# A change to a kernel

A Trainium2 kernel in Tile. Each change is traced through the code before it is run; then its result is given, and at the end why.

## The inputs

From the reference program:

~~~python
D_MODEL = 1024
BATCH = 1
SEQ = 256
DEPTH = 1
D_MIX = D_MODEL
D_S5 = D_MIX // 2
S5_GROUP = 16
N_S5_GROUPS = D_S5 // S5_GROUP
S5_STATE = 64
D_GDN = D_MIX - D_S5
GDN_HEAD_DIM = 128
N_GDN_HEADS = D_GDN // GDN_HEAD_DIM
CONV_WIDTH = 4
CHUNK = 64
D_IN = D_S5 + 4 * D_GDN + 2 * N_GDN_HEADS
N_EXPERT_GROUPS = 4
EXPERTS_PER_GROUP = 8
N_EXPERTS = N_EXPERT_GROUPS * EXPERTS_PER_GROUP
TOP_K_IN_GROUP = 2
D_EXPERT = D_MODEL // 4
N_MOD = 6
EPS = 1e-6
DEPTH_2 = 4
N_MIXERS = 3
N_A = (DEPTH_2 + 2) // 3
N_B = (DEPTH_2 + 1) // 3
N_C = DEPTH_2 // 3
D_FF = 2816
NEG_INF = -1e30
HEADS_A = 16
HEAD_DIM_A = D_MODEL // HEADS_A
LEFT_CHUNKS = 8
BAND = (LEFT_CHUNKS + 1) * CHUNK
REL_CLIP = 128
GMLP_CHUNK = 128
D_GATE = D_MODEL
GMLP_GROUPS = 8
GMLP_GROUP_DIM = D_GATE // GMLP_GROUPS
HEADS_C = 8
HEAD_DIM_C = D_MODEL // (2 * HEADS_C)
Q_BLOCK = 128
_drawn_inputs = setup_inputs
def setup_inputs(seed=0):
    out = dict(first_inputs(seed))
    for name, value in second_inputs(seed + 1).items():
        if name != "x":
            out[name + "_2"] = value
    return out
def setup_inputs(seed=0):
    import zlib
    import numpy as np
    out = dict(_drawn_inputs(seed))
    spreads = {}
    factors = {'norm1_g': 3.311,
     'lam_re': 64.0,
     's5_b_re': 4.045,
     's5_b_im': 2.887,
     's5_c_re': 3.217,
     's5_c_im': 3.653,
     'b_glu': 41.285,
     'gdn_norm_g': 3.7,
     'b_ln_g_2': 3.595,
     'b_ln_b_2': 3.162,
     'c_lambda_2': 2.888,
     'norm2_g': 5.974}
    for name, (base, spread) in spreads.items():
        noise = np.random.default_rng([zlib.crc32(name.encode()), seed]).standard_normal(out[name].shape)
        drawn = base * np.exp(spread * noise) if base else spread * noise
        out[name] = jnp.asarray(drawn.astype(out[name].dtype))
    for name, factor in factors.items():
        out[name] = (out[name] * factor).astype(out[name].dtype)
    return out
~~~

## The kernel

This version passes the check below. Parts that the changes do not touch are left out, as marked.

~~~python
import math
from contextlib import ExitStack
import concourse.bass as bass
import concourse.tile as tile
from concourse import mybir
F32 = mybir.dt.float32
F32R = mybir.dt.float32r
I32 = mybir.dt.int32
AF = mybir.ActivationFunctionType
OP = mybir.AluOpType
PSUM = bass.MemoryType.PSUM
DRAM = bass.MemoryType.DRAM
P = 128
D = 1024
KD = D // P
S = 256
NT = 2
EPS = 1e-6
D_FF = 2816
KF = D_FF // P
def view(ap, offset, dims):
    return bass.AP(tensor=ap.tensor, offset=ap.offset + offset, ap=[list(d) for d in dims])
class Net:
    def __init__(self, nc, tc, ctx):
# ... lines 25 to 32 stand in the diff
        nc.gpsimd.affine_select(out=ident, in_=ident, compare_op=OP.is_equal, fill=0.0, base=0,
                                pattern=[[-1, P]], channel_multiplier=1)
        self.ident = ident
# ... lines 36 to 40 left out
        self.mhalf = self.tile_k([P, 16], "mhalf")
        nc.gpsimd.memset(self.mhalf, -0.5)
    def tile_k(self, shape, name, dt=F32):
        return self.keep.tile(shape, dt, name=name)
    def stage(self, pool, raw, hi, lo):
        self.wp, self.nraw, self.nhi, self.nlo = pool, raw, hi, lo
    def unit(self, src, a):
        nc = self.nc
        raw = self.wp.tile([P, a, 2048 // a], F32, name="raw", bufs=self.nraw)
# ... lines 50 to 69 left out
    def mm3a(self, out, w, kk, cols, x, k, start, stop):
        nc = self.nc
        (xh, xl), (wh, wl) = x, w
        nc.tensor.matmul(out, wh[:, kk, cols], xh[:, k], start=start, stop=False)
        nc.tensor.matmul(out, wh[:, kk, cols], xl[:, k], start=False, stop=False)
        nc.tensor.matmul(out, wl[:, kk, cols], xh[:, k], start=False, stop=stop)
# ... lines 76 to 82 left out
    def split_T(self, hi, lo, k0, t, src, n, gain=None):
        nc = self.nc
        ts = slice(t * P, (t + 1) * P)
        p = self.pt.tile([P, n, P], F32, name="ptr")
        for j in range(n):
            nc.tensor.transpose(p[:, j], src[:, j * P:(j + 1) * P], self.ident)
        if gain is None:
            nc.scalar.activation(hi[:, k0:k0 + n, ts], p, AF.Copy)
            nc.vector.tensor_sub(lo[:, k0:k0 + n, ts], p, hi[:, k0:k0 + n, ts].bitcast(F32))
            return
        for j in range(n):
            g = gain[:, k0 + j:k0 + j + 1]
            nc.scalar.activation(hi[:, k0 + j, ts], p[:, j], AF.Copy, scale=g)
            nc.vector.scalar_tensor_tensor(lo[:, k0 + j, ts], p[:, j], g, hi[:, k0 + j, ts].bitcast(F32),
                                           op0=OP.mult, op1=OP.subtract)
class Blocks(Net):
    def pre(self, t, g, apply_r=False):
        nc, x = self.nc, self.x[t]
        ss = self.sm.tile([P, 1], F32, name="ss")
        nc.scalar.activation(self.junk, x, AF.Square, accum_out=ss)
        r = self.rstd(ss, D)
        if t == 0:
            self.xT = (self.actp.tile([P, KD, S], F32R, name="xTh"), self.actp.tile([P, KD, S], F32R, name="xTl"))
            self.r = {}
        self.r[t] = r
        src = x
# ... lines 109 to 116 left out
        ss = self.sm.tile([P, 2], F32, name="ss2")
# ... lines 118 to 128 left out
    def gain_cols_prep(self, ng):
        nc = self.nc
        self.gains = self.tile_k([P, 2, 96], "gains")
        for h in range(2):
            rows = self.keep.tile([96, P], F32, name="grows", bufs=1)
            nc.gpsimd.dma_start(rows, ng[2 * h:2 * h + 2].rearrange("l s (k n) -> (l s k) n", n=P))
            p = self.pt.tile([P, 96], F32, name="ptr")
            nc.tensor.transpose(p, rows, self.ident[0:96, 0:96])
            nc.vector.tensor_copy(self.gains[:, h], p)
# ... lines 138 to 140 left out
    def gain_rows(self, src, n=D, name="grow", bufs=2):
# ... lines 142 to 147 left out
    def chunk_B(self, us, t):
        p = self.ps.tile([P, 512], F32, name="acc")
        for k in range(KD):
            self.mm3(p, self.xT, k, t, us[k // 4], k % 4, slice(0, 512), k == 0, k == KD - 1)
        return p
    def chunk_A(self, us, j):
        p = self.ps.tile([P, 2, S], F32, name="acc")
        for i in range(2):
            c = slice((2 * j + i) * P, (2 * j + i + 1) * P)
            for k in range(KD):
                self.mm3a(p[:, i], us[k // 4], k % 4, c, self.xT, k, k == 0, k == KD - 1)
        return p
# ... lines 160 to 168 left out
    def out_proj(self, hT, nk, w, finish, tail=3):
        acc = [[self.ps.tile([P, 512], F32, name="acc") for n in range(2)] for t in range(NT)]
# ... lines 171 to 179 left out
        tail = min(tail, nu)
# ... lines 181 to 189 left out
    def big(self, i, shape, dt=F32):
        return self.actp.tile(shape, dt, name=f"b{i}")
# ... lines 192 to 198 left out
            p = self.pt.tile([P, 2, NT, P], F32, name="ptr")
# ... lines 200 to 222 left out
        s = self.ps.tile([P, 512], F32, name="acc")
# ... lines 224 to 239 left out
        tp = self.pt.tile([P, 384], F32, name="ptr")
# ... lines 241 to 270 left out
        qk = {}
# ... lines 272 to 281 left out
            o = self.work.tile([P, 2, S], F32, name="kT" if j else "qT", tag="t2", bufs=4)
# ... lines 283 to 299 left out
                o = self.ps.tile([P, S], F32, name="acc")
# ... lines 301 to 331 left out
            p = self.pt.tile([P, 4, P], F32, name="ptr")
# ... lines 333 to 355 left out
                p = self.ps.tile([P, 4, P], F32, name="acc")
# ... lines 357 to 365 left out
        N = 2 * D
# ... lines 367 to 400 left out
        qk, ob = {}, {}
# ... lines 402 to 404 left out
            o = self.work.tile([P, 2, S], F32, name="kT" if j else "qT", tag="t2", bufs=4)
# ... lines 406 to 412 left out
            o = [self.ps.tile([P, 2, P], F32, name="acc") for t in range(NT)]
# ... lines 414 to 440 left out
    def second_block(self, ins, done):
        I = ins
        nc = self.nc
        rbd = [self.rel_bias_prep(I["a_rel_bias_2"][j], j) for j in range(2)]
        ng = I["norm_g_2"]
# ... lines 446 to 477 left out
HALF = P
NPAIR = 16
class First(Blocks):
    def g2k(self, name, dt=F32, shape=(P, 4, P)):
        return self.f.tile(list(shape), dt, name=name, tag="g", bufs=self.ng)
# ... lines 483 to 485 left out
        p = self.pt.tile([P, n], F32, name="ptr")
# ... lines 487 to 505 left out
        self.ml = [m[:, 4 + l] for l in range(6)]
# ... lines 507 to 513 left out
        self.ones2 = f.tile([P, 2], F32, name="ones2")
# ... lines 515 to 517 left out
    def ada_rows(self, w, b, n0, lhs):
        nc = self.nc
        m = lhs(0).shape[1]
        p = self.ps.tile([m, 512], F32, name="acc")
        for h in range(2):
            raw = self.wp.tile([P, 4, 512], F32, name="raw", bufs=self.nraw)
            nc.sync.dma_start(raw, view(w, h * 512 * 6 * D + n0, [[6 * D, P], [P * 6 * D, 4], [1, 512]]))
# ... lines 525 to 531 stand in the diff
        self.modd = self.dram.tile([1, 4 * D], F32, name="modd")
        for n in range(8):
            p, bt = self.ada_rows(w, b, 2 * D + n * 512, lambda k: self.cact[:, k:k + 1])
            nc.vector.tensor_add(bt, bt, p)
            nc.gpsimd.dma_start(self.modd[:, n * 512:(n + 1) * 512], bt)
    def mod_row(self, i, c0, name, width=512):
        t = self.g2k(name, F32, (P, width))
        self.nc.gpsimd.dma_start(t, view(self.modd, i * D + c0, [[0, P], [1, width]]))
        return t
# ... lines 541 to 547 stand in the diff
        cb = [self.g2k("cb") for _ in range(2)]
        for h in range(2):
            nc.vector.tensor_copy(cb[h], self.cact[:, 4 * h:4 * h + 4].unsqueeze(2).to_broadcast([P, 4, P]))
        self.xT = (self.f.tile([P, KD, S], F32R, name="xTh"), self.f.tile([P, KD, S], F32R, name="xTl"))
        rs = []
        for t in range(NT):
            ss = self.sm.tile([P, 1], F32, name="ss")
            nc.scalar.activation(self.junk, self.x[t], AF.Square, accum_out=ss)
            rs.append(self.rstd(ss, D))
# ... lines 557 to 563 stand in the diff
            p, sh = self.ada_rows(I["w_ada"], I["b_ada"], c0, lambda k: cb[k // 4][:, k % 4])
            nc.vector.tensor_add(sh, sh, p)
            for t in range(NT):
                a = self.g2k("ain", F32, (P, 512))
                nc.vector.scalar_tensor_tensor(a, self.x[t][:, c0:c0 + 512], rs[t], gr, op0=OP.mult, op1=OP.mult)
                nc.vector.tensor_add(a, a, sh)
                self.split_T(*self.xT, 4 * h, t, a, 4)
    def s5_consts(self, I):
# ... lines 572 to 585 stand in the diff
        lr, li, step, th, a, rho, k, c, s, br, bi, fr, fi, t1, t2, den = [v[:, i] for i in range(16)]
        for i, dst in enumerate((lr, li, step)):
            self.rows_T(dst, lp[:, i])
        V, ec = nc.vector, self.ec
# ... lines 590 to 595 left out
        V.tensor_scalar(k, k, magic, None, op0=OP.add)
# ... lines 597 to 628 left out
        T = (f.tile([P, NPAIR, HALF], F32, name="tc"), f.tile([P, NPAIR, HALF], F32, name="ts"))
        nc.gpsimd.memset(T[0][:, :, 0:1], 1.0)
        nc.gpsimd.memset(T[1][:, :, 0:1], 0.0)
        n = 1
        while n < HALF:
            shp = [P, NPAIR, n]
            cb, sb = c.unsqueeze(2).to_broadcast(shp), s.unsqueeze(2).to_broadcast(shp)
            tt = f.tile([P, NPAIR, HALF // 2], F32, name="uT", bufs=1)[:, :, 0:n]
            src = [x[:, :, 0:n] for x in T]
            dst = [x[:, :, n:2 * n] for x in T]
            V.tensor_mul(dst[0], src[0], cb)
            V.tensor_mul(tt, src[1], sb)
            V.tensor_sub(dst[0], dst[0], tt)
            V.tensor_mul(dst[1], src[0], sb)
# ... lines 643 to 652 left out
            V.tensor_scalar(w[:, 1, :, i], s, 2.0 * i - 1.0, None, op0=OP.mult)
# ... lines 654 to 660 stand in the diff
            nc.gpsimd.memset(bc[i], 0.0)
            for h in range(2):
                r = slice(h * 64, h * 64 + 64)
# ... lines 664 to 670 left out
        for i in range(2):
            p = self.pt.tile([P, 4, P], F32, name="ptr")
            for q in range(4):
                nc.tensor.transpose(p[:, q], bc[i][:, 4 * q:4 * q + 4, :], self.ident)
            nc.scalar.activation(self.bT[:, :, i], p, AF.Copy)
        self.cT = f.tile([P, 3, 4, P], F32, name="cT")
        nc.gpsimd.memset(self.cT, 0.0)
# ... lines 678 to 684 stand in the diff
            for var, sign in (((0, 1.0), (1, -1.0)) if i == 0 else ((2, -1.0),)):
                for h in range(2):
                    r = slice(h * 64, h * 64 + 64)
                    sel = lambda z: z.rearrange("p q (j h n) -> p (q j) h n", h=2, n=16)[:, :, h]
                    nc.vector.tensor_scalar(sel(self.cT[r, var]), sel(p[r]), sign, None, op0=OP.mult)
    def s5(self, I):
        nc = self.nc
# ... lines 692 to 704 stand in the diff
                m = self.f.tile([P, 4, P], F32, name="s5m", bufs=2)
                n = self.f.tile([P, 4, P], F32, name="s5n", bufs=2)
                V.tensor_mul(m, p, cb)
# ... lines 708 to 710 left out
                rb = self.rho[:, j:j + 1].to_broadcast([P, P])
                for i in range(2):
                    V.tensor_tensor_scan(n[:, 2 * i], rb, m[:, 2 * i], 0.0, op0=OP.mult, op1=OP.add)
                cr = self.sm.tile([P, 2, 2], F32, name="carry")
                z = n[:, 0:3:2, P - 1]
                G = nc.gpsimd
# ... lines 717 to 728 stand in the diff
            for i in range(2):
                c = slice((2 * j + i) * P, (2 * j + i + 1) * P)
                for k in range(4):
                    self.mm3a(p[:, i], us, k, c, (yh, yl), k, k == 0, k == 3)
            for i in range(2):
                q = 2 * j + i
                s = self.g2k("sig", F32, (P, S))
                nc.scalar.activation(s, p[:, i], AF.Sigmoid, bias=self.pk[:, 52 + q:53 + q])
# ... lines 737 to 752 stand in the diff
        nc.vector.tensor_copy(ab, p8)
        p = self.pt.tile([P, NT, 8], F32, name="ptr")
        for t in range(NT):
            nc.tensor.transpose(p[:, t], ab[:, t * P:(t + 1) * P], self.ident[0:8, 0:8])
# ... lines 757 to 764 stand in the diff
        for t in range(NT):
            V.tensor_add(x[:, :, t], p[:, t, 0:4].rearrange("p (a c) -> p a c", a=2), dtb[:, :, t])
            V.tensor_copy(beta[:, :, t], p[:, t, 4:8].rearrange("p (a c) -> p a c", a=2))
        x, beta, al, ax, g, gc, tail, egc, tmp = map(fl, (x, beta, al, ax, g, gc, tail, egc, tmp))
# ... lines 769 to 771 left out
        V.scalar_tensor_tensor(ax, x, 0.0, ax, op0=OP.max, op1=OP.add)
        V.scalar_tensor_tensor(g, ax, -1.0, al, op0=OP.mult, op1=OP.mult)
        nc.scalar.activation(beta, beta, AF.Sigmoid)
        pg = self.pt.tile([P, 2, 8], F32, name="ptr")
# ... lines 776 to 782 left out
    def conv(self, p, i0, name):
        nc = self.nc
        a = self.g2k(name, F32, (P, 2, S))
        for h in range(2):
            w = [self.pk[:, 12 * j + i0 + h:12 * j + i0 + h + 1] for j in range(4)]
            nc.scalar.activation(a[:, h], p[:, h], AF.Copy, scale=w[3])
            for d in range(1, 4):
                nc.vector.scalar_tensor_tensor(a[:, h, d:], p[:, h, 0:S - d], w[3 - d], a[:, h, d:],
                                               op0=OP.mult, op1=OP.add)
        nc.scalar.activation(a, a, AF.Silu)
        return a
    def gdn_pair(self, hp, qT, kT, vT, sz):
# ... lines 795 to 812 stand in the diff
            A.activation(o, p, AF.Copy)
            return o
        def prod(lhs, rhs):
            p = bank()
            for i in range(4):
                T.matmul(p[:, i], lhs(i), rhs(i), start=True, stop=True)
            return p
        pk = head_T(kT)
        ssk = sm.tile([P, 4], F32, name="ssk")
        for i in range(4):
            A.activation(self.junk[:, 0:P], pk[:, i], AF.Square, accum_out=ssk[:, i:i + 1])
# ... lines 824 to 835 stand in the diff
            V.scalar_tensor_tensor(et[:, i], p[:, i], col["gc"][:, i:i + 1], self.mneg, op0=OP.subtract, op1=OP.add)
        A.activation(et, et, AF.Exp)
# ... lines 838 to 966 stand in the diff
    def moe_rows(self, I):
        nc = self.nc
        self.mrow = []
        for h in range(2):
            c0 = h * 512
            gr = self.g2k("g2r", F32, (P, 512))
# ... lines 973 to 981 left out
        ss = self.sm.tile([P, 1], F32, name="ss")
        nc.scalar.activation(self.junk, x, AF.Square, accum_out=ss)
# ... lines 984 to 992 left out
            p = self.pt.tile([P, 4, P], F32, name="ptr")
# ... lines 994 to 1002 left out
        nc.vector.tensor_tensor(o, v, m.to_broadcast([P, NT, n]), op=OP.is_equal)
# ... lines 1004 to 1006 left out
        nc.vector.tensor_tensor(o, o, w.to_broadcast([P, NT, n]), op=OP.is_equal)
        return m, o
    def moe_consts(self, I):
# ... lines 1010 to 1014 left out
        nc.gpsimd.iota(self.desc, pattern=[[-1, 8]], base=16, channel_multiplier=0,
                       allow_small_or_imprecise_dtypes=True)
# ... lines 1017 to 1023 stand in the diff
        self.before, self.ones = tri[:, 0], tri[:, 1]
    def route(self):
        nc, sm, V, A = self.nc, self.sm, self.nc.vector, self.nc.scalar
        X = mybir.AxisListType.X
        p = self.ps.tile([36, S], F32, name="acc")
# ... lines 1029 to 1032 left out
        p = self.pt.tile([P, NT, 36], F32, name="ptr")
# ... lines 1034 to 1038 left out
        m, og = self.first_max(gl, 4, self.desc[:, 0:4], "og")
# ... lines 1040 to 1042 left out
        pg = sm.tile([P, NT, 1], F32, name="pg", bufs=1)
        V.tensor_reduce(pg, e, axis=X, op=OP.add)
# ... lines 1045 to 1049 left out
        sel = sm.tile([P, NT, 8], F32, name="sel", bufs=1)
# ... lines 1051 to 1059 left out
        V.tensor_scalar(w1, w2, 1.0, None, op0=OP.add)
# ... lines 1061 to 1063 left out
        cw = sm.tile([P, NT, 8], F32, name="cw", bufs=1)
# ... lines 1065 to 1067 left out
        p = self.pt.tile([P, 3, 4], F32, name="ptr")
# ... lines 1069 to 1075 left out
        rk = sm.tile([P, NT], F32, name="rk1", bufs=1)
        V.tensor_reduce(rk, rank, axis=X, op=OP.add)
        cnt = sm.tile([P, 4], F32, name="cnt", bufs=1)
        V.tensor_copy(cnt, p[:, 2])
        self.og, self.cw, self.rk, self.cnt = og, cw, rk, cnt
        return self.gather([(g, 0.0) for g in range(NG)], "")
    def gather(self, passes, tag):
        nc, V, A = self.nc, self.nc.vector, self.nc.scalar
        n = len(passes)
        pg = self.f.tile([P, NT, n, P], F32R, name="uT")
        for t in range(NT):
            for i, (g, base) in enumerate(passes):
                if g is None:
                    V.tensor_scalar(pg[:, t, i], self.slot, base, self.rk[:, t:t + 1], op0=OP.add, op1=OP.is_equal)
                else:
                    V.tensor_scalar(pg[:, t, i], self.slot, self.rk[:, t:t + 1], self.og[:, t, g:g + 1],
                                    op0=OP.is_equal, op1=OP.mult)
        xg = []
        for part in range(2):
            x = []
            for k in range(KD):
                p = self.ps.tile([P, n * P], F32, name="acc")
                for t in range(NT):
                    nc.tensor.matmul(p, self.mi[part][:, t, k * P:(k + 1) * P], pg[:, t], start=t == 0, stop=t == 1)
                o = self.g2k("xg", F32R, (P, n * P))
                if k % 2:
                    V.tensor_copy(o, p)
                else:
                    A.activation(o, p, AF.Copy)
                x.append(o)
            xg.append(x)
        pf = pg.bitcast(F32)
        p = self.pt.tile([P, n, 8], F32, name="ptr")
        for i in range(n):
            for t in range(NT):
                nc.tensor.matmul(p[:, i], pf[:, t, i], self.cw[:, t], start=t == 0, stop=t == 1)
        cws = self.sm.tile([P, n, 8], F32, name="cws", bufs=1)
        V.tensor_copy(cws, p)
        back = self.f.tile([P, n, S], F32R, name="bT")
        for t in range(NT):
            p = self.pt.tile([P, n, P], F32, name="ptr")
            for i in range(n):
                nc.tensor.transpose(p[:, i], pf[:, t, i], self.ident)
            A.activation(back[:, :, t * P:(t + 1) * P], p, AF.Copy)
        return xg, cws, back
    def experts(self, group, weights, gathered, i):
        nc, V, A = self.nc, self.nc.vector, self.nc.scalar
        xg, cws, back = gathered
        acc = [self.ps.tile([P, 512], F32, name="acc") for n in range(2)]
# ... lines 1125 to 1128 left out
            p = self.pt.tile([P, 2, P], F32, name="ptr")
# ... lines 1130 to 1140 left out
        for e in range(NE):
            gu, wd = weights(e)
            us = [self.unit(gu[h], 4) for h in range(2)]
            p = self.ps.tile([P, 512], F32, name="acc")
            for k in range(KD):
# ... lines 1146 to 1152 stand in the diff
            pend.append((e, h, wd))
            if len(pend) > 1:
                down(*pend.pop(0))
        down(*pend.pop(0))
        yh, yl = [self.f.tile([P, 2, 512], F32R, name=nm) for nm in ("xTh", "xTl")]
# ... lines 1158 to 1164 left out
                p = self.ps.tile([P, 512], F32, name="acc")
# ... lines 1166 to 1173 left out
        self.gt2 = self.f.tile([P, 2, 512], F32, name="cT")
# ... lines 1175 to 1185 left out
        fl = self.sm.tile([1, 2], F32, name="over", bufs=1)
# ... lines 1187 to 1203 left out
class Whole(Moe):
    def run(self, I, out):
        nc, tc, ctx = self.nc, self.tc, self.ctx
        self.dram = ctx.enter_context(tc.tile_pool(name="dram", bufs=1, space=DRAM))
        self.stage(ctx.enter_context(tc.tile_pool(name="w", bufs=2)), 3, 4, 4)
        self.junk = self.tile_k([P, D], "junk", mybir.dt.bfloat16)
# ... lines 1210 to 1223 stand in the diff
            ss = self.sm.tile([P, 1], F32, name="ss")
            nc.scalar.activation(self.junk, x, AF.Square, accum_out=ss)
# ... lines 1226 to 1241 left out
def build(nc, tc, ins, out):
    I = dict(ins)
# ... lines 1244 to 1270 left out
~~~

## The check

Each version is built for the chip and then run in the instruction-level simulator with its race detector on. The run must end, and the outputs must be finite and agree with the reference within bounds. A version can fail by a data race, a semaphore race, a deadlock, NaN or inf, wrong values, a read of memory that it has not written, or a refusal by the build. The simulator fills memory that was never written with NaN and refuses most reads of bytes that still belong to an earlier tile. Tile gives a tile its slot at its first write; tiles of one tag take their slots in the order in which the code first writes them, while other ready work may be reordered; a deadlock over slots is found when the kernel is built.

## Change 1, to the kernel above

~~~diff
--- before.py
+++ after.py
@@ -25,8 +25,6 @@
         self.nc, self.tc, self.ctx = nc, tc, ctx
         self.nt = 10
         self.keep = ctx.enter_context(tc.tile_pool(name="keep", bufs=1))
-        self.ps = ctx.enter_context(tc.tile_pool(name="ps", bufs=6, space=PSUM))
-        self.pt = ctx.enter_context(tc.tile_pool(name="pt", bufs=2, space=PSUM))
         self.sm = ctx.enter_context(tc.tile_pool(name="sm", bufs=2))
         ident = self.tile_k([P, P], "ident")
         nc.gpsimd.memset(ident, 1.0)
@@ -525,7 +523,7 @@
             for k in range(4):
                 nc.tensor.matmul(p, lhs(4 * h + k), raw[:, k], start=(h == 0 and k == 0), stop=(h == 1 and k == 3))
         bt = self.g2k("bada", F32, (m, 512))
-        nc.gpsimd.dma_start(bt, view(b, n0, [[0, m], [1, 512]]))
+        nc.scalar.dma_start(bt, view(b, n0, [[0, m], [1, 512]]))
         return p, bt
     def mod_rest(self, w, b):
         nc = self.nc
@@ -541,7 +539,7 @@
     def modulated_input(self, I):
         nc = self.nc
         rows = self.g2k("crow", F32, (8, P))
-        nc.gpsimd.dma_start(rows, I["c"].rearrange("o (k n) -> (o k) n", k=KD))
+        nc.scalar.dma_start(rows, I["c"].rearrange("o (k n) -> (o k) n", k=KD))
         self.cact = self.f.tile([P, KD], F32, name="cact")
         self.rows_T(self.cact, rows)
         nc.scalar.activation(self.cact, self.cact, AF.Silu)
@@ -557,7 +555,7 @@
         for h in range(2):
             c0 = h * 512
             gr = self.g2k("g1r", F32, (P, 512))
-            nc.gpsimd.dma_start(gr, view(I["norm1_g"], c0, [[0, P], [1, 512]]))
+            nc.scalar.dma_start(gr, view(I["norm1_g"], c0, [[0, P], [1, 512]]))
             p, sc = self.ada_rows(I["w_ada"], I["b_ada"], D + c0, lambda k: cb[k // 4][:, k % 4])
             nc.vector.scalar_tensor_tensor(sc, p, 1.0, sc, op0=OP.add, op1=OP.add)
             nc.vector.tensor_mul(gr, gr, sc)
@@ -572,14 +570,14 @@
         nc, f, sm = self.nc, self.f, self.sm
         lp = self.g2k("lp", F32, (16, 3, P))
         st = self.g2k("lst", F32, (16, 2))
-        nc.gpsimd.dma_start(lp[:, 0], I["lam_re"].rearrange("(j a) p -> j (a p)", a=2))
-        nc.gpsimd.dma_start(lp[:, 1], I["lam_im"].rearrange("(j a) p -> j (a p)", a=2))
-        nc.gpsimd.dma_start(st, I["log_step"].rearrange("(j a) -> j a", a=2))
+        nc.scalar.dma_start(lp[:, 0], I["lam_re"].rearrange("(j a) p -> j (a p)", a=2))
+        nc.scalar.dma_start(lp[:, 1], I["lam_im"].rearrange("(j a) p -> j (a p)", a=2))
+        nc.scalar.dma_start(st, I["log_step"].rearrange("(j a) -> j a", a=2))
         nc.vector.tensor_copy(lp[:, 2].rearrange("j (a p) -> j a p", a=2), st.unsqueeze(2).to_broadcast([16, 2, 64]))
         pk = self.g2k("pk", F32, (56, P))
-        nc.gpsimd.dma_start(pk[0:48], I["conv_w"].rearrange("w (i n) -> (w i) n", n=P))
-        nc.gpsimd.dma_start(pk[48:52], I["s5_d"].rearrange("(i n) -> i n", n=P))
-        nc.gpsimd.dma_start(pk[52:56], I["b_glu"].rearrange("(i n) -> i n", n=P))
+        nc.scalar.dma_start(pk[0:48], I["conv_w"].rearrange("w (i n) -> (w i) n", n=P))
+        nc.scalar.dma_start(pk[48:52], I["s5_d"].rearrange("(i n) -> i n", n=P))
+        nc.scalar.dma_start(pk[52:56], I["b_glu"].rearrange("(i n) -> i n", n=P))
         self.pk = f.tile([P, 56], F32, name="pkT")
         self.rows_T(self.pk, pk)
         v = f.tile([P, 18, NPAIR], F32, name="s5v")
@@ -654,7 +652,7 @@
         self.tab, self.w128 = T, (w[:, 0], w[:, 1])
         bt = [self.g2k("b_in", F32, (P, NPAIR, 16)) for _ in range(2)]
         for x, nm in zip(bt, ("s5_b_re", "s5_b_im")):
-            nc.gpsimd.dma_start(x, view(I[nm], 0, [[16, P], [2048, NPAIR], [1, 16]]))
+            nc.scalar.dma_start(x, view(I[nm], 0, [[16, P], [2048, NPAIR], [1, 16]]))
         bc = [self.g2k("bc", F32, (P, NPAIR, 32)) for _ in range(2)]
         tm = self.g2k("btm", F32, (P, NPAIR, 16))
         for i in range(2):
@@ -678,7 +676,7 @@
         for i, nm in enumerate(("s5_c_re", "s5_c_im")):
             cin = self.g2k("c_in", F32, (P, 4, 2, 64))
             for h in range(2):
-                nc.gpsimd.dma_start(cin[:, :, h], view(I[nm], 0, [[64, P], [64 * P, 4], [1, 64]]))
+                nc.scalar.dma_start(cin[:, :, h], view(I[nm], 0, [[64, P], [64 * P, 4], [1, 64]]))
             p = self.pt.tile([P, 4, P], F32, name="ptr")
             for q in range(4):
                 nc.tensor.transpose(p[:, q], cin[:, q], self.ident)
@@ -692,13 +690,12 @@
         uT = self.uT
         tcs = [t.unsqueeze(2) for t in self.tab]
         V = nc.vector
-        y = uT
         for q in range(4):
-            py = self.ps.tile([P, S], F32, name="acc")
+            py = self.sp.tile([P, S], F32, name="py")
             for jj in range(4):
                 j = 4 * q + jj
                 ch = slice(32 * jj, 32 * jj + 32)
-                p = self.ps.tile([P, 4, P], F32, name="acc")
+                p = self.sp.tile([P, 4, P], F32, name="bu")
                 for i in range(2):
                     nc.tensor.matmul(p[:, 2 * i:2 * i + 2], self.bT[ch, q, i], uT[ch, q], start=True, stop=True)
                 cb, sb = [t[:, j].to_broadcast([P, 4, P]) for t in tcs]
@@ -717,12 +714,22 @@
                 G.tensor_tensor(cr[:, 0], z[:, ::-1], self.w128[1][:, j], op=OP.mult)
                 G.tensor_tensor(cr[:, 1], z, self.w128[0][:, j], op=OP.mult)
                 G.tensor_tensor(cr[:, 1], cr[:, 1], cr[:, 0], op=OP.add)
-                self.s5_rest(j, q, jj, m, n, cr, rb, cb, sb, py)
-            V.scalar_tensor_tensor(y[:, q], uT[:, q], self.pk[:, 48 + q:49 + q], py, op0=OP.mult, op1=OP.add)
-        nc.scalar.activation(y, y, AF.Gelu_apprx_tanh)
+                for i in range(2):
+                    V.tensor_tensor_scan(n[:, 2 * i + 1], rb, m[:, 2 * i + 1], cr[:, 1, i:i + 1],
+                                         op0=OP.mult, op1=OP.add)
+                V.tensor_mul(m, n, cb)
+                V.tensor_mul(n, n, sb)
+                for i, (var, src) in enumerate(((0, m[:, 0:2]), (1, n[:, 2:4]), (2, n[:, 0:2]), (2, m[:, 2:4]))):
+                    nc.tensor.matmul(py[ch], self.cT[:, var, q, ch], src, start=i == 0, stop=i == 3)
+                yield
+            V.scalar_tensor_tensor(uT[:, q], uT[:, q], self.pk[:, 48 + q:49 + q], py, op0=OP.mult, op1=OP.add)
+    def glu(self, I):
+        nc, V, y = self.nc, self.nc.vector, self.uT
         yh, yl = [self.f.tile([P, 4, S], F32R, name=nm) for nm in ("tc", "ts")]
-        nc.scalar.activation(yh, y, AF.Copy)
-        V.tensor_sub(yl, y, yh.bitcast(F32))
+        for q in range(4):
+            nc.scalar.activation(y[:, q], y[:, q], AF.Gelu_apprx_tanh)
+            nc.scalar.activation(yh[:, q], y[:, q], AF.Copy)
+            V.tensor_sub(yl[:, q], y[:, q], yh[:, q].bitcast(F32))
         us = self.unit(view(I["w_glu"], 0, [[512, P], [P * 512, 4], [1, 512]]), 4)
         for j in range(2):
             p = self.ps.tile([P, 2, S], F32, name="acc")
@@ -737,16 +744,6 @@
                 V.tensor_mul(s, s, y[:, q])
                 nc.scalar.activation(self.cat[0][:, q], s, AF.Copy)
                 V.tensor_sub(self.cat[1][:, q], s, self.cat[0][:, q].bitcast(F32))
-    def s5_rest(self, j, q, jj, m, n, cr, rb, cb, sb, py):
-        nc = self.nc
-        V = nc.vector
-        ch = slice(32 * jj, 32 * jj + 32)
-        for i in range(2):
-            V.tensor_tensor_scan(n[:, 2 * i + 1], rb, m[:, 2 * i + 1], cr[:, 1, i:i + 1], op0=OP.mult, op1=OP.add)
-        V.tensor_mul(m, n, cb)
-        V.tensor_mul(n, n, sb)
-        for i, (var, src) in enumerate(((0, m[:, 0:2]), (1, n[:, 2:4]), (2, n[:, 0:2]), (2, m[:, 2:4]))):
-            nc.tensor.matmul(py[ch], self.cT[:, var, q, ch], src, start=i == 0, stop=i == 3)
     def gates(self, p8, I):
         nc, f, sm = self.nc, self.f, self.sm
         ab = self.g2k("ab", F32, (8, S))
@@ -757,8 +754,8 @@
         G = f.tile([P, 10, 2, NT, 2], F32, name="gates")
         x, beta, dtb, al, ax, g, gc, tail, egc, tmp = [G[:, i] for i in range(10)]
         for t in range(NT):
-            nc.gpsimd.dma_start(dtb[:, :, t], view(I["dt_bias"], 0, [[0, P], [2, 2], [1, 2]]))
-            nc.gpsimd.dma_start(al[:, :, t], view(I["a_log"], 0, [[0, P], [2, 2], [1, 2]]))
+            nc.scalar.dma_start(dtb[:, :, t], view(I["dt_bias"], 0, [[0, P], [2, 2], [1, 2]]))
+            nc.scalar.dma_start(al[:, :, t], view(I["a_log"], 0, [[0, P], [2, 2], [1, 2]]))
         V = nc.vector
         fl = lambda z: z.rearrange("p a b c -> p (a b c)")
         nc.gpsimd.tensor_tensor(fl(al), self.ec[:, 0:8], fl(al), op=OP.pow)
@@ -795,18 +792,18 @@
         nc, sm, T = self.nc, self.sm, self.nc.tensor
         V, A, G = nc.vector, nc.scalar, nc.gpsimd
         inst = [(t, h) for t in range(NT) for h in range(2)]
-        bank = lambda: self.ps.tile([P, 4, P], F32, name="acc")
-        tb = lambda: self.pt.tile([P, 4, P], F32, name="ptr")
         col = {k: v[:, 4 * hp:4 * hp + 4] for k, v in self.gt.items()}
         bc = lambda z: z.unsqueeze(2).to_broadcast([P, 4, P])
         over = lambda m: m.unsqueeze(1).to_broadcast([P, 4, P])
+        def bank(shape=(P, 4, P)):
+            return self.gd.tile(list(shape), F32, name="gd")
         def head_T(src):
-            p = tb()
+            p = bank()
             for i, (t, h) in enumerate(inst):
                 T.transpose(p[:, i], src[:, h, t * P:(t + 1) * P], self.ident)
             return p
         def inst_T(src, name):
-            p = tb()
+            p = bank()
             for i in range(4):
                 T.transpose(p[:, i], src[:, i], self.ident)
             o = self.g2k(name)
@@ -824,12 +821,12 @@
         rk = self.rstd(ssk, 1.0, name="rk")
         kn = self.g2k("kn")
         V.tensor_mul(kn, pk, bc(rk))
+        yield
         kb = self.g2k("kb")
         V.tensor_mul(kb, kn, bc(col["beta"]))
         knT = inst_T(kn, "knT")
         kbT = inst_T(kb, "kbT")
-        G.tensor_tensor(kb, kb, bc(col["egc"]), op=OP.mult)
-        G.tensor_tensor(kn, kn, bc(col["tail"]), op=OP.mult)
+        yield
         p = prod(lambda i: col["g"][:, i:i + 1].to_broadcast([P, P]), lambda i: self.valid)
         et, eg = self.g2k("et"), self.g2k("eg")
         for i in range(4):
@@ -838,129 +835,161 @@
         A.activation(eg, p, AF.Exp)
         egl = sm.tile([P, 4, 2], F32, name="egl")
         V.tensor_copy(egl, eg.rearrange("p i (b n) -> p i b n", b=2)[:, :, :, 63])
+        yield
         p = prod(lambda i: knT[:, i], lambda i: kbT[:, i])
-        U = self.g2k("U")
+        U = kbT
         V.tensor_mul(U, p, et)
-        p = prod(lambda i: knT[:, i], lambda i: qT[:, inst[i][1], inst[i][0] * P:(inst[i][0] + 1) * P])
-        qk = self.g2k("qk")
-        V.tensor_mul(qk, p, et)
-        qd = self.g2k("qd")
-        for t in range(NT):
-            G.tensor_tensor(qd[:, 2 * t:2 * t + 2], qT[:, :, t * P:(t + 1) * P], eg[:, 2 * t:2 * t + 2], op=OP.mult)
-        q2 = self.g2k("q2", F32, (P, 2, S))
-        A.activation(q2, qT, AF.Square)
-        pq = self.pt.tile([P, 4, 2], F32, name="ptr")
-        for i, (t, h) in enumerate(inst):
-            T.matmul(pq[:, i], q2[:, h, t * P:(t + 1) * P], self.ones2, start=True, stop=True)
-        eq = sm.tile([P, 4], F32, name="eq")
-        V.tensor_scalar(eq, pq[:, :, 0], float(P), P * EPS, op0=OP.mult, op1=OP.add)
-        rq = sm.tile([P, 4], F32, name="rq")
-        G.tensor_tensor(rq, eq, self.mhalf[:, 0:4], op=OP.pow)
         L = inst_T(U, "L")
         Dm, DT = self.g2k("Dm"), self.g2k("DT")
         V.tensor_mul(Dm, U, over(self.mu0))
         V.tensor_sub(Dm, over(self.ident), Dm)
-        G.tensor_tensor(DT, L, over(self.ml[0]), op=OP.mult)
-        G.tensor_tensor(DT, over(self.ident), DT, op=OP.subtract)
+        V.tensor_mul(DT, L, over(self.ml[0]))
+        V.tensor_sub(DT, over(self.ident), DT)
+        yield
         for l in range(1, 6):
             C = self.g2k("C")
-            G.tensor_tensor(C, L, over(self.ml[l]), op=OP.mult)
+            V.tensor_mul(C, L, over(self.ml[l]))
             p = prod(lambda i: C[:, i], lambda i: Dm[:, i])
-            Pm = self.g2k("Pm")
+            Pm = C
             A.activation(Pm, p, AF.Copy)
+            yield
             p = prod(lambda i: DT[:, i], lambda i: Pm[:, i])
             V.tensor_sub(Dm, Dm, p)
             if l < 5:
                 p = prod(lambda i: Pm[:, i], lambda i: DT[:, i])
                 V.tensor_sub(DT, DT, p)
-        pv = head_T(vT)
-        vb = self.g2k("vb")
-        V.tensor_mul(vb, pv, bc(col["beta"]))
-        p = prod(lambda i: Dm[:, i], lambda i: vb[:, i])
+            yield
+            if l == 1:
+                p = prod(lambda i: knT[:, i], lambda i: qT[:, inst[i][1], inst[i][0] * P:(inst[i][0] + 1) * P])
+                qk = et
+                V.tensor_mul(qk, p, et)
+            if l == 2:
+                qd = eg
+                for t in range(NT):
+                    G.tensor_tensor(qd[:, 2 * t:2 * t + 2], qT[:, :, t * P:(t + 1) * P], eg[:, 2 * t:2 * t + 2],
+                                    op=OP.mult)
+                q2 = qT
+                A.activation(q2, qT, AF.Square)
+                pq = bank((P, 4, 2))
+                for i, (t, h) in enumerate(inst):
+                    T.matmul(pq[:, i], q2[:, h, t * P:(t + 1) * P], self.ones2, start=True, stop=True)
+                eq = sm.tile([P, 4], F32, name="eq")
+                V.tensor_scalar(eq, pq[:, :, 0], float(P), P * EPS, op0=OP.mult, op1=OP.add)
+                rq = sm.tile([P, 4], F32, name="rq")
+                G.tensor_tensor(rq, eq, self.mhalf[:, 0:4], op=OP.pow)
+            if l == 3:
+                pv = head_T(vT)
+                for t in range(NT):
+                    V.tensor_mul(vT[:, :, t * P:(t + 1) * P], pv[:, 2 * t:2 * t + 2],
+                                 col["beta"][:, 2 * t:2 * t + 2].unsqueeze(2).to_broadcast([P, 2, P]))
+                G.tensor_tensor(kb, kb, bc(col["egc"]), op=OP.mult)
+            if l == 4:
+                G.tensor_tensor(kn, kn, bc(col["tail"]), op=OP.mult)
+        p = prod(lambda i: Dm[:, i], lambda i: vT[:, inst[i][1], inst[i][0] * P:(inst[i][0] + 1) * P])
         val = self.g2k("val")
         A.activation(val, p, AF.Copy)
         p = prod(lambda i: kb[:, i], lambda i: Dm[:, i])
         kc = self.g2k("kc")
-        A.activation(kc, p, AF.Copy)
+        V.tensor_copy(kc, p)
+        yield
         state = None
         for t in range(NT):
-            po = self.ps.tile([P, 2, P], F32, name="acc")
+            o = self.g2k("o", F32, (P, 2, P))
             for b in range(2):
                 rs = slice(b * 64, b * 64 + 64)
                 vn = val[:, 2 * t:2 * t + 2]
                 if state is not None:
-                    p = self.ps.tile([P, 2, P], F32, name="acc")
+                    p = bank((P, 2, P))
                     for h in range(2):
                         T.matmul(p[rs, h], kc[:, 2 * t + h, rs], state[:, h], start=True, stop=True)
                     V.tensor_sub(vn[rs], vn[rs], p[rs])
+                    yield
                 if (t, b) != (1, 1):
-                    p = self.ps.tile([P, 2, P], F32, name="acc")
+                    p = bank((P, 2, P))
                     for h in range(2):
                         T.matmul(p[:, h], kn[rs, 2 * t + h], vn[rs, h], start=True, stop=True)
-                    new = self.f.tile([P, 2, P], F32, name="state", bufs=2)
+                    new = self.f.tile([P, 2, P], F32, name=f"state{hp}", bufs=2)
                     if state is None:
                         V.tensor_copy(new, p)
                     else:
                         for h in range(2):
                             V.scalar_tensor_tensor(new[:, h], state[:, h], egl[:, 2 * t + h, b:b + 1], p[:, h],
                                                    op0=OP.mult, op1=OP.add)
+                    yield
+                po = bank((P, 2, P))
                 for h in range(2):
                     i = 2 * t + h
                     if state is not None:
                         T.matmul(po[rs, h], qd[:, i, rs], state[:, h], start=True, stop=False)
                     T.matmul(po[rs, h], qk[rs, i, rs], vn[rs, h], start=state is None, stop=True)
+                A.activation(o[rs], po[rs], AF.Copy)
                 state = new
             ss = sm.tile([P, 2], F32, name="oss")
             for h in range(2):
-                A.activation(self.junk[:, 0:P], po[:, h], AF.Square, accum_out=ss[:, h:h + 1])
+                A.activation(self.junk[:, 0:P], o[:, h], AF.Square, accum_out=ss[:, h:h + 1])
             r = rq[:, 2 * t:2 * t + 2]
             V.tensor_mul(ss, ss, r)
             V.tensor_mul(ss, ss, r)
             ro = self.rstd(ss, P, name="ro")
             V.tensor_mul(ro, ro, r)
-            y = self.g2k("yo", F32, (P, 2, P))
-            V.tensor_mul(y, po, ro.unsqueeze(2).to_broadcast([P, 2, P]))
-            V.tensor_mul(y, y, sz[t][:, 2 * hp:2 * hp + 2])
-            self.split_T(*self.cat, 4 + 2 * hp, t, y.rearrange("p h n -> p (h n)"), 2)
+            V.tensor_mul(o, o, ro.unsqueeze(2).to_broadcast([P, 2, P]))
+            V.tensor_mul(o, o, sz[t][:, 2 * hp:2 * hp + 2])
+            yield
+            self.split_T(*self.cat, 4 + 2 * hp, t, o.rearrange("p h n -> p (h n)"), 2)
     def mixer_first(self, I, finish):
-        nc, f = self.nc, self.f
+        nc, f, tc = self.nc, self.f, self.tc
         N = 2568
         w = I["w_in"]
         ch = lambda c0: self.cols(w, N, (c0,), 512)
-        self.s5_consts(I)
-        self.modulated_input(I)
-        us = ch(0)
-        self.uT = f.tile([P, 4, S], F32, name="uT")
-        for j in range(2):
-            nc.scalar.activation(self.uT[:, 2 * j:2 * j + 2], self.chunk_A(us, j), AF.Copy)
-        wab = self.g2k("wab", F32, (P, KD, 8))
-        nc.gpsimd.dma_start(wab, view(w, 2560, [[N, P], [P * N, KD], [1, 8]]))
-        wabs = (self.g2k("wabh", F32R, (P, KD, 8)), self.g2k("wabl", F32R, (P, KD, 8)))
-        nc.scalar.activation(wabs[0], wab, AF.Copy)
-        nc.vector.tensor_sub(wabs[1], wab, wabs[0])
-        p8 = self.ps.tile([8, S], F32, name="acc")
-        for k in range(KD):
-            self.mm3a(p8, wabs, k, slice(0, 8), self.xT, k, k == 0, k == KD - 1)
-        self.gates(p8, I)
-        qkv = {}
-        for i, nm in enumerate(("qT", "kT", "vT")):
-            us = ch(512 + 512 * i)
+        with ExitStack() as pools:
+            pool = lambda n, b: pools.enter_context(tc.tile_pool(name=n, bufs=b, space=PSUM))
+            self.ps, self.gd, self.sp, self.pt = pool("psA", 2), pool("gdA", 3), pool("s5A", 1), pool("ptA", 1)
+            self.modulated_input(I)
+            self.first_consts()
+            self.s5_consts(I)
+            us = ch(0)
+            self.uT = f.tile([P, 4, S], F32, name="uT")
             for j in range(2):
-                qkv[i, j] = self.conv(self.chunk_A(us, j), 4 * i + 2 * j, nm)
-        us = ch(2048)
-        gr = self.f.tile([P, P], F32, name="gdng")
-        nc.gpsimd.dma_start(gr, view(I["gdn_norm_g"], 0, [[0, P], [1, P]]))
-        sz = []
-        for t in range(NT):
-            z = self.g2k("sz")
-            nc.scalar.activation(z.rearrange("p h n -> p (h n)"), self.chunk_B(us, t), AF.Silu)
-            nc.gpsimd.tensor_tensor(z, z, gr.unsqueeze(1).to_broadcast([P, 4, P]), op=OP.mult)
-            sz.append(z)
-        self.cat = (f.tile([P, KD, S], F32R, name="xTh"), f.tile([P, KD, S], F32R, name="xTl"))
-        for hp in range(2):
-            self.gdn_pair(hp, qkv[0, hp], qkv[1, hp], qkv[2, hp], sz)
-        self.s5(I)
-        self.mod_rest(I["w_ada"], I["b_ada"])
+                nc.scalar.activation(self.uT[:, 2 * j:2 * j + 2], self.chunk_A(us, j), AF.Copy)
+            s5 = self.s5(I)
+            next(s5)
+            wab = self.g2k("wab", F32, (P, KD, 8))
+            nc.scalar.dma_start(wab, view(w, 2560, [[N, P], [P * N, KD], [1, 8]]))
+            wabs = (self.g2k("wabh", F32R, (P, KD, 8)), self.g2k("wabl", F32R, (P, KD, 8)))
+            nc.scalar.activation(wabs[0], wab, AF.Copy)
+            nc.vector.tensor_sub(wabs[1], wab, wabs[0])
+            p8 = self.ps.tile([8, S], F32, name="acc")
+            for k in range(KD):
+                self.mm3a(p8, wabs, k, slice(0, 8), self.xT, k, k == 0, k == KD - 1)
+            self.gates(p8, I)
+            qkv = {}
+            for i, nm in ((1, "kT"), (0, "qT"), (2, "vT")):
+                us = ch(512 + 512 * i)
+                for j in range(2):
+                    qkv[i, j] = self.conv(self.chunk_A(us, j), 4 * i + 2 * j, nm)
+                next(s5)
+            us = ch(2048)
+            gr = self.f.tile([P, P], F32, name="gdng")
+            nc.scalar.dma_start(gr, view(I["gdn_norm_g"], 0, [[0, P], [1, P]]))
+            sz = []
+            for t in range(NT):
+                z = self.g2k("sz")
+                nc.scalar.activation(z.rearrange("p h n -> p (h n)"), self.chunk_B(us, t), AF.Silu)
+                nc.vector.tensor_mul(z, z, gr.unsqueeze(1).to_broadcast([P, 4, P]))
+                sz.append(z)
+            self.cat = (f.tile([P, KD, S], F32R, name="xTh"), f.tile([P, KD, S], F32R, name="xTl"))
+            pairs = [self.gdn_pair(hp, qkv[0, hp], qkv[1, hp], qkv[2, hp], sz) for hp in range(2)]
+            live = list(pairs)
+            while live:
+                for g in list(live):
+                    if next(g, 1):
+                        live.remove(g)
+            for _ in s5:
+                pass
+            self.mod_rest(I["w_ada"], I["b_ada"])
+        self.ps = self.ctx.enter_context(tc.tile_pool(name="ps", bufs=6, space=PSUM))
+        self.pt = self.ctx.enter_context(tc.tile_pool(name="pt", bufs=2, space=PSUM))
+        self.glu(I)
         self.out_proj(lambda k: (self.cat, k), KD, I["w_out"], finish)
 NG, NE, FE = 4, 8, 256
 class Moe(First):
@@ -1017,7 +1046,7 @@
         self.slot = f.tile([P, P], F32, name="slot")
         nc.gpsimd.iota(self.slot, pattern=[[1, P]], base=0, channel_multiplier=0,
                        allow_small_or_imprecise_dtypes=True)
-        tri = f.tile([P, 2, P], F32, name="tri")
+        tri = self.g2k("tri", F32, (P, 2, P))
         nc.gpsimd.memset(tri, 1.0)
         nc.gpsimd.affine_select(out=tri[:, 0], in_=tri[:, 0], compare_op=OP.is_gt, fill=0.0, base=0,
                                 pattern=[[1, P]], channel_multiplier=-1)
@@ -1146,7 +1175,7 @@
                 wh, wl = us[k // 4]
                 for s, (a, w) in enumerate(((x[0], wh), (x[0], wl), (x[1], wh))):
                     nc.tensor.matmul(p, a[k], w[:, k % 4], start=k == 0 and s == 0, stop=k == KD - 1 and s == 2)
-            s = self.f.tile([P, 256], F32, name="state", bufs=2)
+            s = self.f.tile([P, 256], F32, name="state0", bufs=2)
             A.activation(s, p[:, 0:256], AF.Silu)
             h = self.g2k("hexp", F32, (P, 256))
             V.scalar_tensor_tensor(h, p[:, 256:512], cws[:, i, e:e + 1], s, op0=OP.mult, op1=OP.mult)
@@ -1210,14 +1239,13 @@
         self.x = [self.tile_k([P, D], f"x{t}") for t in range(NT)]
         for t in range(NT):
             nc.sync.dma_start(self.x[t], I["x"][t * P:(t + 1) * P, :])
-        self.gain_cols_prep(I["norm_g_2"])
         with tc.tile_pool(name="f", bufs=1) as self.f:
             self.ng = 18
-            self.first_consts()
             self.mixer_first(I, lambda t, acc: self.first_residual(t, acc, I))
             self.moe(I)
         self.work = ctx.enter_context(tc.tile_pool(name="work", bufs=2))
         self.actp = ctx.enter_context(tc.tile_pool(name="act", bufs=1))
+        self.gain_cols_prep(I["norm_g_2"])
         gf = self.gain_rows(I["normf_g"])
         for t in range(NT):
             x = self.x[t]
~~~

### Trace

1. Hunks in order.
 - `__init__`: the shared PSUM pools `ps` (6) and `pt` (2) go.
 - `ada_rows`, `modulated_input`, `s5_consts`, `gates`, `mixer_first`: loads move from `nc.gpsimd.dma_start` to `nc.scalar.dma_start`; tiles unchanged.
 - `s5`: becomes a generator; PSUM tags `py` and `bu`; `s5_rest` inlined; the end becomes `glu`, per `q`.
 - `gdn_pair`: becomes a generator; PSUM tag `gd`; `U = kbT`, `Pm = C`, `qk = et`, `qd = eg`, `q2 = qT`, `vb` inside `vT`; new g tile `o`; states tagged `state0`/`state1`.
 - `mixer_first`: four PSUM pools in an ExitStack, constants reordered, two pairs run in turn, pools reopened afterwards.
 - `moe_consts`: `tri` joins tag "g". `experts`: `state` becomes `state0`. `run`: `gain_cols_prep` moves late, `first_consts` moves inside.

2. Is the scalar queue legal for the moved loads? They are plain copies, F32 tile to drawn input, with no cast shown; the Trainium skill's DMA page puts plain transfers on SP/ACT and reserves cast and accumulate for GpSimd. Closed, as far as the input dtypes show.

3. PSUM space. `psA` 2 + `gdA` 3 + `s5A` with tags `py` and `bu` at 1 each (2) + `ptA` 1 = 8 banks. `acc` is [P,2,256] F32 = 2048 bytes, one bank, and `bu` [P,4,128] is the same. After the `with`, `ps` 6 + `pt` 2 = 8. The eight banks per partition are exactly filled both times, so space closes. `gain_cols_prep` uses `self.pt`, and its new place comes after the reopening.

4. Are names written before their first read? `modulated_input` now precedes `first_consts`; its printed lines use `self.ident`, `self.junk`, `self.x`, all made earlier. `rows_T` and `rstd` have left-out bodies, so nothing is claimed of them. `self.gains` is read only by the later block in the printed lines.

5. s5 as generator: 16 trips, one yield each. `next(s5)` is taken once plus three times, and `for _ in s5` finishes the other twelve, including the last `scalar_tensor_tensor` for q = 3. `py` with one slot stays live over four trips, then is read, and the next `py` waits for that read. No work between two trips needs tag `py`, so this does not block. s5 takes its tiles from `s5m`, `s5n`, `carry`, and none from "g".

6. Driver of the pairs: `if next(g, 1): live.remove(g)`. A bare `yield` gives None, so the pair stays; at exhaustion 1 is returned and it is removed. Pair 0 and pair 1 therefore trace segment by segment in turn. Question: how many "g" slots does that need? `g2k` gives every tile `tag="g", bufs=self.ng`, and `self.ng = 18`.

7. Count by hand, a tile being held until its last accessor.
 - Entry: `qT`, `kT`, `vT` for two pairs = 6, `sz` = 2. Total 8. (`wab`, `ab` and similar are finished.)
 - Round 1: `kn` for each pair, +2. `kT` is last read by `head_T(kT)`, -2. Total 8.
 - Round 2: `kb`, `knT`, `kbT` for each, +6. Total 14.
 - Round 3: `et`, `eg` for each, +4. Total 18.
 - Round 4, pair 0: `U = kbT` takes none; `L = inst_T(U, "L")` asks for the 19th; then `Dm` and `DT`.

8. Can any of the 18 be released before `L` of pair 0 is written? Each pair's tiles:
 - `sz`: read at the very end by `V.tensor_mul(o, o, sz[t]...)`.
 - `kn`: read by the state matmul; `kb`: by the `kc` product, which needs the final `Dm`.
 - `vT`: read by the `val` product, which needs the final `Dm`.
 - `et`, `eg`: live on as `qk` and `qd` to the output matmuls.
 - `kbT`: live as `U`, read by `V.tensor_mul(Dm, U, ...)`; `Dm` is first written after `L` in the tag's order, so it needs a slot later than `L`.
 - `knT` and `qT`: `knT` is last read by the `qk` product at l == 1; `qT` by `pq` at l == 2.

9. The last line needs care: the `qk` product reads only `knT` and `qT`, so it has no data dependence on `L`. Could the scheduler pull it forward and free `knT`? Its output is a `bank()` of tag `gd`, and tiles of one tag are first written in code order. Ahead of it in that order stand the products of l = 1, first `prod(lambda i: C[:, i], lambda i: Dm[:, i])`. `C` is computed from `L`, so that bank cannot be written before `L` is. Hence `qk`'s bank cannot be first written, and `knT` stays. `qT` follows, since `pq` is a later `gd` bank still. Pair 1 is in the same position: its own `U` is released only through its `Dm`, which comes after pair 0's `L` in tag "g".

10. So the 19th first write waits on releases that all follow it. This closes into a cycle: `L` of pair 0 needs a slot; every slot's release needs a "g" tile or a `gd` bank behind `L`. The removed sequential form ran pair 0 to its end first, so only one pair's six working tiles coexisted with the inputs (7 + 6 = 13 at the same point), and the reuse aliases save nothing before `U`.

11. Remaining places, briefly. `gd` has three slots; pair 1's `bank` after `L`'s copy would wait as well, a consequence only. `vT` overwritten in place follows the transposes read through `pv`, so it is ordered by data. `q2 = qT` overwrites after the `qk` and `qd` reads, which precede it in code. `Pm = C` overwrites `C` after its product. `o[rs]` is written in both 64-row halves before the Square reads `o`.

12. Weighing. The value rewrites and the PSUM space show no fault. The slot count is fixed by the printed lines: 18 held, and a 19th requested in round 4, on every schedule. Tile finds such a cycle while building, ahead of any simulated access. The forecast is a deadlock over the slots of tag "g".

Verdict before the run: it deadlocks (chance of passing: 4 in 100).

### Result

The version deadlocked.

~~~text
DeadlockException: Deadlock detected!
Tile grows_5988 (needed by I-5989, InstDMACopy from kernel.py::132) is waiting for a slot of tag 'grows' (without tag= or offset=, a tile's tag is its name) of pool 'keep' (bufs=1); all of that tag's slots are held by grows_5983.
Tile L_1322 (needed by I-1323, InstActivation from kernel.py::810) is waiting for a slot of tag 'g' of pool 'f' (bufs=18); all of that tag's slots are held by eg_1287, eg_1302, et_1286, et_1301, kbT_1263, kbT_1279, kb_1249, kb_1265, knT_1256, knT_1272, kn_1231, kn_1247, qT_892, qT_951, sz_1159, sz_1187, vT_1049, vT_1108.
Tile acc_2111 (needed by I-2114, InstMatmult from kernel.py::524) is waiting for a slot of tag 'acc' (without tag= or offset=, a tile's tag is its name) of pool 'psA' (bufs=2); all of that tag's slots are held by acc_2077, acc_2094.
Tile raw_2135 (needed by I-2136, InstDMACopy from kernel.py::522) is waiting for a slot of tag 'raw' (without tag= or offset=, a tile's tag is its name) of pool 'w' (bufs=3); all of that tag's slots are held by raw_2112, raw_2118, raw_2129.
If the tiles on a line above must be live at the same time, raise bufs= for their tag or give some of them another tag.
  line 1295, in kernel: with tile.TileContext(nc) as tc:
~~~

## Trying a fix

Steps 7 to 10 found it: `L_1322` is the 19th tile of tag `g`, whose 18 slots hold exactly the tiles counted there. The repair must house `L`, `Dm`, `DT` and `C` elsewhere; tags `xTh` and `xTl` stand idle until the first `split_T` into `self.cat`.

~~~diff
--- before.py
+++ after.py
@@ -803,9 +803,10 @@
                 T.transpose(p[:, i], src[:, h, t * P:(t + 1) * P], self.ident)
             return p
-        def inst_T(src, name):
+        def inst_T(src, name, o=None):
             p = bank()
             for i in range(4):
                 T.transpose(p[:, i], src[:, i], self.ident)
-            o = self.g2k(name)
+            if o is None:
+                o = self.g2k(name)
             A.activation(o, p, AF.Copy)
             return o
@@ -840,6 +841,7 @@
         U = kbT
         V.tensor_mul(U, p, et)
-        L = inst_T(U, "L")
-        Dm, DT = self.g2k("Dm"), self.g2k("DT")
+        wk = self.f.tile([P, 4, 4, P], F32, name=("xTh", "xTl")[hp])
+        L = inst_T(U, "L", wk[:, 0])
+        Dm, DT, C = wk[:, 1], wk[:, 2], wk[:, 3]
         V.tensor_mul(Dm, U, over(self.mu0))
         V.tensor_sub(Dm, over(self.ident), Dm)
@@ -848,5 +850,4 @@
         yield
         for l in range(1, 6):
-            C = self.g2k("C")
             V.tensor_mul(C, L, over(self.ml[l]))
             p = prod(lambda i: C[:, i], lambda i: Dm[:, i])
~~~

Tag `g` peaks at 18 in round 3 and falls once both `kbT` tiles are read. Each scratch tile takes 8 KiB, the size of its tag, so no space is added. Its last read, the `kc` product, precedes every write of `self.cat` in code order, and `self.xT` is finished before it. The other deadlock lines are likely consequences. Remaining risks are the mixed dtypes of one tag and a numeric or race fault that the deadlock hid. Chance of passing: 80 in 100.

The patched version passed the check.

The pass confirms that moving `L`, `Dm`, `DT` and `C` out of tag "g" removes the deadlock; the patched version was not run on a chip. It cures the fault and keeps the two pairs in turn. It gives up a separate slot for each level's `C`, and the first write of each `self.cat` tile now waits for the `wk` tile of its own tag. The try says that the repair must house `C` elsewhere too, but by count `C` could have stayed in "g" once `L`, `Dm` and `DT` had left it. A larger `self.ng` is another place; whether its space fits is not shown.

## Why change 1 failed

The deciding rule is the one given with the check: the tiles of one tag are first written in code order, so when all slots of a tag are held, the next tile can get one only if some holder's last accessor can be issued ahead of that tile's first write. The order within another tag can matter too, here that of the `gd` banks. Before the change the driver called `gdn_pair` once for each pair and finished it, so the working tiles of only one pair had to be held beside the inputs.

On a chip. The build stops while the instructions are being ordered, so no program exists and nothing reaches a chip.

The trace in hindsight. Steps 7 to 9 decided it, and they hold: the tile count matches the message, and step 9 shut the one escape, an early `qk` product. Step 11's remark that a pair 1 `bank` would wait too holds only as a wait on data. Read as a wait over the three `gd` slots, it is not borne out: the message has no `gd` line, and by count only the two banks transposed for `L` are held, so the third slot is free and the next product waits for `C`, not for a slot. Step 4's remark on where `self.gains` is read leans on left-out lines. The failing run left the value rewrites untested, because the build stopped. The patched version ran them and passed, as step 12's reading of the values and of the PSUM space expected, and no second fault showed.

To carry over. When sequential code becomes generators run in turn over one shared tag, add up the tiles that all the generators hold, at each first write in the combined order and not only at the yields, against `bufs`. Where the next tile would exceed it, check whether at least one holder's last accessor can be issued before the waiting first write, taking into account the order of other tags such as a PSUM tag.
